# A change to a kernel

A Trainium2 kernel in Tile. Each change is traced through the code before it is run; then its result is given, and at the end why.

## The inputs

From the reference program:

~~~python
D_MODEL = 1024
BATCH = 1
SEQ = 512
DEPTH = 2
ROPE_THETA = 10000.0
NORM_EPS = 1e-6
Q_BLOCK = 128
NEG_INF = -1e30
N_BRANCHES = 3
DIFF_HEADS = 4
DIFF_HEAD_DIM = 64
DIFF_V_DIM = 2 * DIFF_HEAD_DIM
DIFF_WIDTH = DIFF_HEADS * DIFF_V_DIM
DIL_PATTERNS = ((128, 1), (512, 4), (2048, 16))
DIL_HEADS = 4
DIL_HEAD_DIM = 64
DIL_WIDTH = DIL_HEADS * DIL_HEAD_DIM
MLA_HEADS = 8
MLA_NOPE_DIM = 64
MLA_ROPE_DIM = 32
MLA_V_DIM = 64
MLA_Q_LORA = 768
MLA_KV_LORA = 256
MLA_WIDTH = MLA_HEADS * MLA_V_DIM
MLP_HIDDEN = 4 * D_MODEL
IN_COLS = (2 * DIFF_HEADS * 2 * DIFF_HEAD_DIM + DIFF_WIDTH
           + len(DIL_PATTERNS) * 3 * DIL_HEADS * DIL_HEAD_DIM
           + MLA_Q_LORA + MLA_KV_LORA + MLA_ROPE_DIM
           + N_BRANCHES * D_MODEL)
kernel_name = "hybrid_gated_diff_dilated_mla_encoder"
_drawn_inputs = setup_inputs
def setup_inputs(seed: int = 0) -> dict:
    key = jax.random.key(seed)
    ks = jax.random.split(key, 20)
    def nrm(k, shape, fan_in):
        return jax.random.normal(k, shape, jnp.float32) * (fan_in ** -0.5)
    def gain(k, shape):
        return 1.0 + 0.05 * jax.random.normal(k, shape, jnp.float32)
    return {
        "x": jax.random.normal(ks[0], (BATCH, SEQ, D_MODEL), jnp.float32),
        "w_in": nrm(ks[1], (DEPTH, D_MODEL, IN_COLS), D_MODEL),
        "b_gate": 0.01 * jax.random.normal(ks[2], (DEPTH, N_BRANCHES, D_MODEL), jnp.float32),
        "g_mix": gain(ks[3], (DEPTH, D_MODEL)),
        "diff_lambda": 0.1 * jax.random.normal(ks[4], (DEPTH, 4, DIFF_HEAD_DIM), jnp.float32),
        "g_diff": gain(ks[5], (DEPTH, DIFF_V_DIM)),
        "g_cq": gain(ks[6], (DEPTH, MLA_Q_LORA)),
        "g_ckv": gain(ks[7], (DEPTH, MLA_KV_LORA)),
        "w_uq": nrm(ks[8], (DEPTH, MLA_Q_LORA, MLA_HEADS * (MLA_NOPE_DIM + MLA_ROPE_DIM)), MLA_Q_LORA),
        "w_ukv": nrm(ks[9], (DEPTH, MLA_KV_LORA, MLA_HEADS * (MLA_NOPE_DIM + MLA_V_DIM)), MLA_KV_LORA),
        "w_o_diff": nrm(ks[10], (DEPTH, DIFF_WIDTH, D_MODEL), DIFF_WIDTH),
        "w_o_dil": nrm(ks[11], (DEPTH, DIL_WIDTH, D_MODEL), DIL_WIDTH),
        "w_o_mla": nrm(ks[12], (DEPTH, MLA_WIDTH, D_MODEL), MLA_WIDTH),
        "w_out": nrm(ks[13], (DEPTH, D_MODEL, D_MODEL), D_MODEL),
        "g_mlp": gain(ks[14], (DEPTH, D_MODEL)),
        "w_up": nrm(ks[15], (DEPTH, D_MODEL, MLP_HIDDEN), D_MODEL),
        "w_down": nrm(ks[16], (DEPTH, MLP_HIDDEN, D_MODEL), MLP_HIDDEN),
        "g_final": gain(ks[17], (D_MODEL,)),
    }
def setup_inputs(seed=0):
    import zlib
    import numpy as np
    out = dict(_drawn_inputs(seed))
    spreads = {}
    factors = {'b_gate': 8.0, 'g_cq': 8.0, 'g_ckv': 8.0}
    for name, (base, spread) in spreads.items():
        noise = np.random.default_rng([zlib.crc32(name.encode()), seed]).standard_normal(out[name].shape)
        drawn = base * np.exp(spread * noise) if base else spread * noise
        out[name] = jnp.asarray(drawn.astype(out[name].dtype))
    for name, factor in factors.items():
        out[name] = (out[name] * factor).astype(out[name].dtype)
    return out
~~~

## The kernel

This version passes the check below.

~~~python
import math
from contextlib import ExitStack
import concourse.bass as bass
import concourse.tile as tile
from concourse import mybir
from concourse._compat import with_exitstack
from concourse.masks import make_identity
F32 = mybir.dt.float32
F32R = mybir.dt.float32r
I32 = mybir.dt.int32
AF = mybir.ActivationFunctionType
OP = mybir.AluOpType
AX = mybir.AxisListType
PSUM = bass.MemoryType.PSUM
DRAM = bass.MemoryType.DRAM
S = 512
DM = 1024
KD = DM // 128
NL = 2
EPS = 1e-6
NEG = -1e30
LAY = {}
_o = 0
for _n, _w in ([("dq", 512), ("dk", 512), ("dv", 512)]
               + [(f"{t}{g}", 256) for g in range(3) for t in "qkv"]
               + [("cq", 768), ("ckv", 256), ("kr", 32)]
               + [(f"gate{i}", 1024) for i in range(3)]):
    LAY[_n] = _o
    _o += _w
IN_COLS = _o
def MARK(nc):
    def f(label):
        i = nc.cur_bb.bb.instructions
        MARKS.append((i[-1].name if len(i) else "", label))
    return f
MARKS = []
SEQS = ("mq0 mq1 mq2 dv0 mq3 du0 g20 g21 g22 g23",
        "du1 g24 y20 g25 y21 dv1 y22 g26 du2 y23 g27 y24 du3 y25 y26 y27 bv0 bv1 bs0 bo00 g00 g01",
        "bo01 g02 g03 y00 bv2 bs1 y01 g04 y02 bo10 g05 y03 g06 y04 bo11 g07 y05 y06 y07 g10 g11 g12 g13",
        "g14 y10 g15 y11 g16 y12 g17 y13 y14 y15 y16 y17")
@with_exitstack
def trunk(ctx, tc, x, w_in, b_gate, g_mix, diff_lambda, g_diff, g_cq, g_ckv, w_uq, w_ukv,
          w_o_diff, w_o_dil, w_o_mla, w_out, g_mlp, w_up, w_down, g_final,
          c_rope, c_mrope, c_mask0, c_mask12, out, stop=None, dbg=None):
    nc = tc.nc
    ten, act, dve = nc.tensor, nc.scalar, nc.vector
    if not tc.info.flags.auto_bufs:
        ctx.enter_context(tc.manual_schedule())
    BB = {} if tc.info.flags.auto_bufs else dict(bufs=1)
    cst = ctx.enter_context(tc.tile_pool(name="cst", bufs=1))
    sb = ctx.enter_context(tc.tile_pool(name="sb", **BB))
    ps = ctx.enter_context(tc.tile_pool(name="ps", **BB, space=PSUM))
    dr = ctx.enter_context(tc.tile_pool(name="dr", bufs=1, space=DRAM))
    BUFS = dict(co=8, qk=6, om=4, rx=2, t=5, v=4, pt=3, p=4, raw=2, wh=2, wl=2)
    cnt = [0]
    FIX = dict(t=6,pt=3,qk=8)
    mark = MARK(nc)
    AB = tc.info.flags.auto_bufs
    def T(tag, shape=None, dt=F32):
        cnt[0] += 1
        if shape is None:
            shape = dict(t=[128, S], th=[128, S], o=[128, S], p=[128, S], pd=[128, 1024], raw=[128, 2048]).get(tag, [128, 2, S])
        return sb.tile(shape, dt, name=f"{tag}_{cnt[0]}", tag=tag, **({} if AB and tag not in FIX else dict(bufs=FIX[tag])))
    def H(tag):
        return T(tag, [128, 2, S], F32R)
    def small(n, dt=F32):
        cnt[0] += 1
        return sb.tile([128, n], dt, name=f"sm_{cnt[0]}", tag=f"sm{n}", **({} if AB else dict(bufs=4)))
    def P(tag, shape=(128, S)):
        cnt[0] += 1
        return ps.tile(list(shape), F32, name=f"ps_{tag}{cnt[0]}", tag=tag,
                       bufs=dict(mm=4, s=2, tp=1, av=1)[tag])
    def dma(dst, src):
        return nc.sync.dma_start(dst, src)
    def copy(dst, src, scale=1.0):
        return act.activation(dst, src, AF.Copy, scale=scale)
    big = cst.tile([128, 2824], F32, name="big")
    CR = big[:, 0:1024].rearrange("p (a n) -> p a n", a=2)
    R = big[:, 1024:1536]
    mask0 = big[:, 1536:2432]
    mask12 = big[:, 2432:2688].rearrange("p (g k) -> p g k", g=2)
    ident = big[:, 2688:2816]
    ones = big[:, 2816:2817]
    make_identity(nc, ident)
    dve.memset(ones, 1.0)
    dma(mask0, c_mask0)
    dma(mask12, c_mask12.rearrange("p (g k) -> p g k", g=2))
    def load(src, shape):
        n = 1
        for d in shape:
            n *= d
        r = T("raw")
        v = r[:, :n]
        if len(shape) == 2:
            v = v.rearrange("p (k n) -> p k n", n=shape[1])
        elif len(shape) == 3:
            v = v.rearrange("p (k a n) -> p k a n", a=shape[1], n=shape[2])
        nc.gpsimd.dma_start(v, src)
        return v
    def wview(w, k0, kc, c0, n):
        return w[k0 * 128:(k0 + kc) * 128, c0:c0 + n].rearrange("(k p) n -> p k n", p=128)
    def split(src, kc, n, pieces=None):
        wh = T("wh", [128, 1024], F32R)
        wl = T("wl", [128, 1024], F32R)
        if pieces is None:
            pieces = [(src, lambda w: w[:, :kc * n].rearrange("p (k n) -> p k n", n=n))]
        for s_, f in pieces:
            copy(f(wh), s_)
            dve.tensor_sub(f(wl), s_, f(wh))
        v = [w[:, :kc * n].rearrange("p (k n) -> p k n", n=n) for w in (wh, wl)]
        return v[0], v[1]
    def mm3(o, wh, wl, acts, c0=0, m=128, first=True, last=True, kw=0):
        n = len(acts)
        for k in range(n):
            lh = wh[:, kw + k, c0:c0 + m]
            ll = wl[:, kw + k, c0:c0 + m]
            ten.matmul(o, lh, acts[k][:, 0], start=first and k == 0, stop=False)
            ten.matmul(o, lh, acts[k][:, 1], start=False, stop=False)
            ten.matmul(o, ll, acts[k][:, 0], start=False, stop=last and k == n - 1)
    def hilo(dst, src):
        copy(dst[:, 0], src)
        dve.tensor_sub(dst[:, 1], src, dst[:, 0])
    def rsqrt(v, n):
        y = small(n, I32)
        dve.tensor_scalar(y, v.bitcast(I32), 1, None, op0=OP.arith_shift_right)
        f = small(n)
        dve.tensor_scalar(f.bitcast(I32), y, -1, 0x5f3759df, op0=OP.mult, op1=OP.add)
        for _ in range(3):
            t = small(n)
            dve.tensor_mul(t, f, f)
            dve.tensor_mul(t, t, v)
            dve.tensor_scalar(t, t, -0.5, 1.5, op0=OP.mult, op1=OP.add)
            g = small(n)
            dve.tensor_mul(g, f, t)
            f = g
        return f
    def token_sums(acc):
        p = P("tp")
        for j in range(4):
            ten.matmul(p[:, j:j + 1], acc[:, 128 * j:128 * j + 128], ones, start=True, stop=True)
        return p[:, 0:4]
    def spread(st):
        p = P("tp")
        for j in range(4):
            ten.transpose(p[:, 128 * j:128 * j + 128], st[:, j:j + 1].to_broadcast([128, 128]), ident)
        return p
    dcnt = [0]
    def dump(ap):
        if dbg is not None:
            dma(dbg[dcnt[0]], ap)
            dcnt[0] += 1
    xs = dr.tile([128, KD, S], F32, name="xs")
    hall = cst.tile([128, KD, 2, S], F32R, name="hall")
    h = [hall[:, k] for k in range(KD)]
    class Norm:
        def __init__(self, gvec):
            self.g = gvec
            self.acc = None
        def chunk(self, k, xk):
            self.split(k, xk)
            self.sq(xk)
        def split(self, k, xk):
            g = self.g[:, k:k + 1]
            copy(h[k][:, 0], xk, scale=g)
            dve.scalar_tensor_tensor(h[k][:, 1], xk, g, h[k][:, 0], OP.mult, OP.subtract)
        def sq(self, xk):
            if self.acc is None:
                self.acc = sb.tile([128, S], F32, name=f"acc{cnt[0]}", tag="acc", bufs=1)
                act.activation(self.acc, xk, AF.Square)
            else:
                t = T("t")
                act.activation(t, xk, AF.Square)
                dve.tensor_add(self.acc, self.acc, t)
        def stat(self, d, tag):
            p = token_sums(self.acc)
            v = small(4)
            dve.tensor_scalar(v, p, 1.0 / d, EPS, op0=OP.mult, op1=OP.add)
            y = rsqrt(v, 4)
            o = sb.tile([128, 4], F32, name=f"{tag}{cnt[0]}", tag=tag, bufs=2)
            dve.tensor_copy(o, y)
            return o
    def vec(src, n, tag):
        cnt[0] += 1
        t = sb.tile([128, n], F32, name=f"{tag}{cnt[0]}", tag=tag, bufs=2)
        dma(t, src.rearrange("(k p) -> p k", p=128))
        return t
    xr = x[0].rearrange("(p r) d -> r p d", r=4)
    xin = [T("v", [128, 2, S]) for _ in range(4)]
    for a in range(2):
        for r in range(4):
            dma(xin[r][:, a], xr[r][:, S * a:S * a + S])
    norm = Norm(vec(g_mix[0], KD, "gv"))
    xt = []
    for k in range(KD):
        p = P("mm")
        for r in range(4):
            ten.transpose(p[:, 128 * r:128 * r + 128], xin[r][:, k // 4, 128 * (k % 4):128 * (k % 4) + 128], ident)
        if k % 2 == 0:
            xp = T("co", [128, 2, S])
        xt.append(xp[:, k % 2])
        copy(xt[k], p)
        norm.split(k, xt[k])
    for k in range(KD):
        dma(xs[:, k], xt[k])
        norm.sq(xt[k])
    def layer(l, norm):
        mark("start")
        lam_init = 0.8 - 0.6 * math.exp(-0.3 * l)
        W = w_in[l]
        gcq = vec(g_cq[l], 6, "gcq")
        gckv = vec(g_ckv[l], 2, "gckv")
        gd = vec(g_diff[l], 1, "gd")
        dve.tensor_scalar(gd, gd, 1.0 - lam_init, None, op0=OP.mult)
        gmlp = vec(g_mlp[l], KD, "gv")
        bg = sb.tile([128, 3, KD], F32, name=f"bg{l}", tag="bg", bufs=2)
        dma(bg, b_gate[l].rearrange("i (k p) -> p i k", p=128))
        dve.tensor_scalar(bg, bg, 0.5, None, op0=OP.mult)
        dl = T("t")
        dma(dl[:, :256], bass.AP(tensor=diff_lambda.tensor, offset=diff_lambda.offset + l * 256,
                                 ap=[[0, 128], [1, 256]]))
        l2 = small(2)
        for i in range(2):
            dve.tensor_tensor_reduce(dl[:, 256 + 64 * i:320 + 64 * i], dl[:, 128 * i:128 * i + 64],
                                     dl[:, 128 * i + 64:128 * i + 128], 1.0, 0.0, OP.mult, OP.add,
                                     accum_out=l2[:, i:i + 1])
        le = small(2)
        act.activation(le, l2, AF.Exp)
        nlam = sb.tile([128, 1], F32, name=f"nlam{l}", tag="nlam", bufs=2)
        dve.tensor_sub(nlam, le[:, 1:2], le[:, 0:1])
        dve.tensor_scalar(nlam, nlam, -lam_init, None, op0=OP.add)
        Rt = norm.stat(DM, "Rt")
        rp = spread(Rt)
        dma(CR, c_rope.rearrange("p (a n) -> p a n", a=2))
        copy(R, rp)
        for a in range(2):
            dve.tensor_mul(CR[:, a], CR[:, a], rp)
        mark("lat")
        def latent(name, n, g):
            nk = n // 128
            raws = []
            nm = Norm(None)
            for c in range(0, n, 256):
                rw = load(wview(W, 0, 8, LAY[name] + c, 256), [8, 256])
                ct = T("qk", [128, 2, S])
                for i in range(2):
                    wh, wl = split(rw[:, :, 128 * i:128 * i + 128], 8, 128)
                    p = P("mm")
                    mm3(p, wh, wl, h)
                    copy(ct[:, i], p)
                    nm.sq(p)
                    raws.append(ct[:, i])
            pt = token_sums(nm.acc)
            r2 = small(4)
            dve.tensor_mul(r2, Rt, Rt)
            v = small(4)
            dve.tensor_mul(v, pt, r2)
            dve.tensor_scalar(v, v, 1.0 / n, EPS, op0=OP.mult, op1=OP.add)
            y = rsqrt(v, 4)
            f = small(4)
            dve.tensor_mul(f, y, Rt)
            fp = spread(f)
            res = []
            for k in range(nk):
                t = T("t")
                dve.scalar_tensor_tensor(t, raws[k], g[:, k:k + 1], fp, OP.mult, OP.mult)
                c = H("co")
                hilo(c, t)
                res.append(c)
            return res
        mark("ckv")
        ckv = latent("ckv", 256, gckv)
        mark("kr")
        mro = [T("t"), T("t")]
        for a in range(2):
            dma(mro[a], c_mrope[:, a * S:(a + 1) * S])
        rw = load(wview(W, 0, 8, LAY["kr"], 32), [8, 32])
        wh = T("wh", [128, 1024], F32R)
        wl = T("wl", [128, 1024], F32R)
        whv, wlv = (w[:, :512].rearrange("p (k n) -> p k n", n=64) for w in (wh, wl))
        for a in range(2):
            z = whv[:, :, 32 * a:32 * a + 32]
            dve.memset(whv[:, :, 32 * a + 16:32 * a + 32].bitcast(F32), 0.0)
            dve.memset(wlv[:, :, 32 * a + 16:32 * a + 32].bitcast(F32), 0.0)
            copy(whv[:, :, 32 * a:32 * a + 16], rw[:, :, 16 * a:16 * a + 16])
            dve.tensor_sub(wlv[:, :, 32 * a:32 * a + 16], rw[:, :, 16 * a:16 * a + 16],
                           whv[:, :, 32 * a:32 * a + 16])
        p = P("mm")
        mm3(p[:64], whv, wlv, h, m=64)
        for a in range(2):
            dve.tensor_mul(mro[a][:64], mro[a][:64], R[:64])
        t1, t2 = T("t"), T("t")
        dve.tensor_mul(t1[:64], p[:64], mro[0][:64])
        dve.tensor_mul(t2[0:32], p[32:64], mro[1][32:64])
        dve.tensor_mul(t2[32:64], p[0:32], mro[1][0:32])
        dve.tensor_sub(t1[0:32], t1[0:32], t2[0:32])
        dve.tensor_add(t1[32:64], t1[32:64], t2[32:64])
        kr = H("rx")
        copy(kr[:64, 0], t1[:64])
        dve.tensor_sub(kr[:64, 1], t1[:64], kr[:64, 0])
        krd = dr.tile([32, 2, S], F32, name=f"krd{l}")
        dma(krd[0:16], kr.bitcast(F32)[0:16])
        dma(krd[16:32], kr.bitcast(F32)[32:48])
        mark("cq")
        cq = latent("cq", 768, gcq)
        mark("KV")
        rw = load(wview(w_ukv[l], 0, 2, 0, 1024), [2, 8, 128])
        pk = [(rw[:, :, :, 0:64], lambda w: w.rearrange("p (k h d) -> p k h d", h=8, d=64))]
        khw, klw = split(None, 2, 512, pk)
        knope = []
        kdr = dr.tile([8, 64, 2, S], F32, name=f"kdr{l}")
        for pr in range(4):
            p = P("mm")
            mm3(p, khw, klw, ckv, c0=128 * pr)
            t = H("rx")
            copy(t[:, 0], p)
            dve.tensor_sub(t[:, 1], p, t[:, 0])
            dma(kdr[2 * pr:2 * pr + 2], t.bitcast(F32))
        pv = [(rw[:, :, :, 64:128], lambda w: w.rearrange("p (k h d) -> p k h d", h=8, d=64))]
        vhw, vlw = split(None, 2, 512, pv)
        V = [H("v").rearrange("p a (b c) -> p (a b) c", c=256) for _ in range(4)]
        def vwrite(dst, src, scale=None):
            for hd in range(2):
                hi, lo = (0, 64) if hd == 0 else (192, 128)
                s_ = src[:, 64 * hd:64 * hd + 64]
                if scale is None:
                    copy(dst[:, hi:hi + 64], s_)
                    dve.tensor_sub(dst[:, lo:lo + 64], s_, dst[:, hi:hi + 64])
                else:
                    copy(dst[:, hi:hi + 64], s_, scale=scale)
                    dve.scalar_tensor_tensor(dst[:, lo:lo + 64], s_, scale, dst[:, hi:hi + 64],
                                             OP.mult, OP.subtract)
        def vproj(o, wh, wl, acts, b, n, first=True, last=True):
            for k in range(len(acts)):
                a0 = acts[k][:, 0, 128 * b:128 * b + 128]
                a1 = acts[k][:, 1, 128 * b:128 * b + 128]
                st = first and k == 0
                en = last and k == len(acts) - 1
                ten.matmul(o, a0, wh[:, k, :n], start=st, stop=False)
                ten.matmul(o, a0, wl[:, k, :n], start=False, stop=False)
                ten.matmul(o, a1, wh[:, k, :n], start=False, stop=en)
        for b in range(4):
            p = P("mm")
            vproj(p, vhw, vlw, ckv, b, 512)
            for pr in range(4):
                vwrite(V[pr][:, b], p[:, 128 * pr:128 * pr + 128])
        mark("rq")
        mrq = [T("t"), T("t")]
        for a in range(2):
            dma(mrq[a], c_mrope[:, a * S:(a + 1) * S])
        wq4 = w_uq[l].rearrange("(k p) (h d) -> p k h d", p=128, d=96)
        rw = T("raw")[:, :1536].rearrange("p (k h d) -> p k h d", h=8, d=32)
        for k in range(6):
            dma(rw[:, k], wq4[:, k, :, 64:96])
        xp = []
        for a in range(2):
            pc = [(rw[:, :, :, 16 * a:16 * a + 16],
                   lambda w: w[:, :768].rearrange("p (k h d) -> p k h d", h=8, d=16))]
            wh, wl = split(None, 6, 128, pc)
            p = P("mm")
            mm3(p, wh, wl, cq)
            xp.append(p)
        def rope(x1, x2, c, s):
            ta, tb = T("t"), T("t")
            dve.tensor_mul(ta, x1, c)
            dve.tensor_mul(tb, x2, s)
            dve.tensor_sub(ta, ta, tb)
            r1 = H("rx")
            hilo(r1, ta)
            ta, tb = T("t"), T("t")
            dve.tensor_mul(ta, x2, c)
            dve.tensor_mul(tb, x1, s)
            dve.tensor_add(ta, ta, tb)
            r2 = H("rx")
            hilo(r2, ta)
            return r1, r2
        r1, r2 = rope(xp[0], xp[1], mrq[0], mrq[1])
        rqd = dr.tile([8, 2, 16, 2, S], F32, name=f"rqd{l}")
        dma(rqd[:, 0], r1.bitcast(F32))
        dma(rqd[:, 1], r2.bitcast(F32))
        def mla_q(pr):
            rw = load(None, [6, 128]) if False else None
            rw = T("raw")[:, :768].rearrange("p (k h d) -> p k h d", h=2, d=64)
            for i in range(2):
                dma(rw[:, :, i], wq4[:, :, 2 * pr + i, 0:64])
            wh, wl = split(rw.rearrange("p k h d -> p k (h d)"), 6, 128)
            p = P("mm")
            mm3(p, wh, wl, cq)
            t = H("rx")
            copy(t[:, 0], p)
            dve.tensor_sub(t[:, 1], p, t[:, 0])
            heads = []
            for i in range(2):
                hd = 2 * pr + i
                qq, kk = H("qk"), H("qk")
                dma(qq.bitcast(F32)[0:64], t.bitcast(F32)[64 * i:64 * i + 64])
                dma(qq.bitcast(F32)[64:96], rqd[hd].rearrange("a d b n -> (a d) b n"))
                dma(kk.bitcast(F32)[0:64], kdr[hd])
                dma(kk.bitcast(F32)[64:96], krd)
                heads.append((qq, kk))
            return heads
        def transposed(blocks):
            p = P("tp")
            for i, s_ in enumerate(blocks):
                ten.transpose(p[:, 128 * i:128 * i + 128], s_, ident)
            t = H("pt")
            copy(t[:, 0], p)
            dve.tensor_sub(t[:, 1], p, t[:, 0])
            return t
        def av_head(av, i, O):
            t = T("t")
            r, o = (slice(0, 64), slice(64, 128)) if i == 0 else (slice(64, 128), slice(0, 64))
            copy(t[r], av[o])
            dve.tensor_add(t[r], t[r], av[r])
            copy(O[r, 0], t[r])
            dve.tensor_sub(O[r, 1], t[r], O[r, 0])
        def softmax_block(sp, n, scale, tgt):
            m = small(1)
            dve.reduce_max(m, sp, axis=AX.X)
            dve.tensor_scalar(m, m, -scale, None, op0=OP.mult)
            lsum = small(1)
            act.activation(tgt, sp, AF.Exp, bias=m, scale=scale, accum_out=lsum)
            return lsum
        def av_dense(av, V, vs, pb, hf, last=True):
            for kp in range(2):
                t = transposed([pb[j][:, 128 * (2 * kp + kj):128 * (2 * kp + kj) + 128]
                                for kj in range(2) for j in range(2)])
                for kj in range(2):
                    for u in range(2):
                        ten.matmul(av[:, 256 * hf:256 * hf + 256], V[:, 2 * kp + kj, vs],
                                   t[:, u, 256 * kj:256 * kj + 256],
                                   start=kp == 0 and kj == 0 and u == 0,
                                   stop=last and kp == 1 and kj == 1 and u == 1)
        def mla_half(pr, i, heads, O, hf, st):
            sc = 96 ** -0.5
            qq, kk = heads[i]
            if hf == 0:
                st["av"] = P("av")
            av = st["av"]
            pb = []
            for b in (2 * hf, 2 * hf + 1):
                sp = P("s")
                q0 = qq[:96, 0, 128 * b:128 * b + 128]
                q1 = qq[:96, 1, 128 * b:128 * b + 128]
                ten.matmul(sp, q0, kk[:96, 0], start=True, stop=False)
                ten.matmul(sp, q0, kk[:96, 1], start=False, stop=False)
                ten.matmul(sp, q1, kk[:96, 0], start=False, stop=True)
                pp = T("p")
                ls = softmax_block(sp, S, sc, pp)
                rl = small(1)
                dve.reciprocal(rl, ls)
                dve.tensor_scalar(pp, pp, rl, None, op0=OP.mult)
                pb.append(pp)
            av_dense(av, V[pr], slice(128 * i, 128 * i + 128), pb, hf)
            if hf == 1:
                av_head(av, i, O)
        def qk_unit(cols):
            rw = T("raw").rearrange("p (k c d) -> p k c d", c=4, d=64)
            if cols[1] == cols[0] + 64 and cols[3] == cols[2] + 64:
                for i in range(2):
                    dma(rw[:, :, 2 * i:2 * i + 2].rearrange("p k c d -> p k (c d)"),
                        wview(W, 0, 8, cols[2 * i], 128))
            else:
                for i in range(4):
                    dma(rw[:, :, i], wview(W, 0, 8, cols[i], 64))
            xp = []
            for a in range(2):
                pc = [(rw[:, :, :, 32 * a:32 * a + 32].rearrange("p k c d -> p (k c) d"),
                       lambda w: w.rearrange("p (k d) -> p k d", d=32))]
                wh, wl = split(None, 8, 128, pc)
                p = P("mm")
                mm3(p, wh, wl, h)
                xp.append(p)
            rr = rope(xp[0], xp[1], CR[:, 0], CR[:, 1])
            q2 = H("qk")
            kks = []
            for i in range(2):
                kk = H("qk")
                for a in range(2):
                    src = rr[a].bitcast(F32)
                    for u in range(2):
                        dma(q2.bitcast(F32)[64 * u + 32 * a:64 * u + 32 * a + 32, i],
                            src[32 * i:32 * i + 32, u])
                        dma(kk.bitcast(F32)[64 * u + 32 * a:64 * u + 32 * a + 32],
                            src[64 + 32 * i:96 + 32 * i])
                kks.append(kk)
            return q2, kks
        def diff_v(hp):
            rw = load(wview(W, 0, 8, LAY["dv"] + 256 * hp, 256), [8, 256])
            VH, VL = (H("v").rearrange("p a (b c) -> p (a b) c", c=256) for _ in range(2))
            ws = [split(rw[:, 4 * i:4 * i + 4], 4, 256) for i in range(2)]
            for b in range(4):
                p = P("mm")
                for i in range(2):
                    vproj(p[:, :256], ws[i][0], ws[i][1], h[4 * i:4 * i + 4], b, 256,
                          first=i == 0, last=i == 1)
                copy(VH[:, b], p[:, :256], scale=Rt[:, b:b + 1])
                dve.scalar_tensor_tensor(VL[:, b], p[:, :256], Rt[:, b:b + 1], VH[:, b],
                                         OP.mult, OP.subtract)
            return VH, VL
        def diff_half(hd, unit, Vh, Vl, O, hf, st):
            q2, kks = unit
            sc = 64 ** -0.5
            if hf == 0:
                st["o"] = T("o")
                st["s"] = sb.tile([128, 4], F32, name=f"sinv{cnt[0]}", tag="sinv", bufs=2)
            o, sinv = st["o"], st["s"]
            vc = 128 * (hd % 2)
            if True:
                av = P("av", [128, 2, 256])
                pb = []
                for b in (2 * hf, 2 * hf + 1):
                    pp, ls = [], []
                    for i in range(2):
                        sp = P("s")
                        qb = q2[:, i, 128 * b:128 * b + 128]
                        ten.matmul(sp, qb, kks[i][:, 0], start=True, stop=False)
                        ten.matmul(sp, qb, kks[i][:, 1], start=False, stop=True)
                        t = T("p")
                        ls.append(softmax_block(sp, S, sc, t))
                        pp.append(t)
                    dve.reciprocal(sinv[:, b:b + 1], ls[0])
                    c = small(1)
                    dve.reciprocal(c, ls[1])
                    dve.tensor_mul(c, c, ls[0])
                    dve.tensor_mul(c, c, nlam)
                    dve.scalar_tensor_tensor(pp[0], pp[1], c, pp[0], OP.mult, OP.add)
                    pb.append(pp[0])
                for kp in range(2):
                    t = transposed([pb[j][:, 128 * (2 * kp + kj):128 * (2 * kp + kj) + 128]
                                    for kj in range(2) for j in range(2)])
                    for kj in range(2):
                        kc = 2 * kp + kj
                        a0 = t[:, 0, 256 * kj:256 * kj + 256]
                        a1 = t[:, 1, 256 * kj:256 * kj + 256]
                        ten.matmul(av[:, 0], Vh[:, kc, vc:vc + 128], a0, start=kc == 0, stop=False)
                        ten.matmul(av[:, 0], Vh[:, kc, vc:vc + 128], a1, start=False, stop=False)
                        ten.matmul(av[:, 0], Vl[:, kc, vc:vc + 128], a0, start=False, stop=kc == 3)
                copy(o[:, 256 * hf:256 * hf + 256], av[:, 0])
            if hf == 0:
                return
            sq = T("t")
            act.activation(sq, o, AF.Square)
            pt = token_sums(sq)
            s2 = small(4)
            dve.tensor_mul(s2, sinv, sinv)
            v = small(4)
            dve.tensor_mul(v, pt, s2)
            dve.tensor_scalar(v, v, 1.0 / 128, EPS, op0=OP.mult, op1=OP.add)
            y = rsqrt(v, 4)
            f = small(4)
            dve.tensor_mul(f, y, sinv)
            fp = spread(f)
            dve.scalar_tensor_tensor(sq, o, gd, fp, OP.mult, OP.mult)
            hilo(O, sq)
        def dil_v(parts, VT):
            rw = T("raw").rearrange("p (k c) -> p k c", c=256)
            for i, (g, pr) in enumerate(parts):
                dma(rw[:, :, 128 * i:128 * i + 128], wview(W, 0, 8, LAY[f"v{g}"] + 128 * pr, 128))
            ws = [split(rw[:, 4 * i:4 * i + 4], 4, 256) for i in range(2)]
            for q in parts:
                VT[q] = H("v").rearrange("p a (b c) -> p (a b) c", c=256)
            for b in range(4):
                p = P("mm")
                for i in range(2):
                    vproj(p[:, :256], ws[i][0], ws[i][1], h[4 * i:4 * i + 4], b, 256,
                          first=i == 0, last=i == 1)
                for i, q in enumerate(parts):
                    vwrite(VT[q][:, b], p[:, 128 * i:128 * i + 128], scale=Rt[:, b:b + 1])
        def dil_half(hs, VT, pr, i, O, hf, st):
            sc = 64 ** -0.5
            vs = slice(128 * i, 128 * i + 128)
            av = P("av", [128, 2, 2, 128])
            if True:
                pb = []
                for b in (2 * hf, 2 * hf + 1):
                    bs = slice(128 * b, 128 * b + 128)
                    s0 = P("s")
                    q, kk = hs[0]
                    ten.matmul(s0, q[:, bs], kk[:, 0], start=True, stop=False)
                    ten.matmul(s0, q[:, bs], kk[:, 1], start=False, stop=True)
                    s1 = P("s", [128, 2, 2, 128])
                    for g in (1, 2):
                        q, kk = hs[g]
                        ten.matmul(s1[:, g - 1], q[:, bs], kk[:, :, bs], start=True, stop=True)
                    pd = T("pd")
                    pp = pd[:, :768]
                    m = small(2)
                    dve.tensor_tensor_reduce(pp[:, :S], s0, mask0[:, 128 * (3 - b):128 * (3 - b) + S],
                                             1.0, -3e38, OP.add, OP.max, accum_out=m[:, 0:1])
                    t = pd[:, 768:].rearrange("p (g k) -> p g k", g=2)
                    dve.tensor_add(t, s1[:, :, 1], mask12)
                    dve.tensor_tensor_reduce(pp[:, S:].rearrange("p (g k) -> p g k", g=2), s1[:, :, 0], t,
                                             1.0, -3e38, OP.add, OP.max, accum_out=m[:, 1:2])
                    mm = small(1)
                    dve.tensor_max(mm, m[:, 0:1], m[:, 1:2])
                    dve.tensor_scalar(mm, mm, -sc, None, op0=OP.mult)
                    ls = small(1)
                    act.activation(pp, pp, AF.Exp, bias=mm, scale=sc, accum_out=ls)
                    rl = small(1)
                    dve.reciprocal(rl, ls)
                    dve.tensor_scalar(pp, pp, rl, None, op0=OP.mult)
                    pb.append(pp)
                t = transposed([pb[j][:, S + 128 * g:S + 128 * g + 128] for g in range(2) for j in range(2)])
                for g in range(2):
                    for j in range(2):
                        c = 256 * g + 128 * j
                        ten.matmul(av[:, j], VT[1 + g, pr][:, 2 * hf + j, vs], t[:, :, c:c + 128],
                                   start=g == 0 and j == 0, stop=False)
                for kp in range(2):
                    t = transposed([pb[j][:, 128 * (2 * kp + kj):128 * (2 * kp + kj) + 128]
                                    for kj in range(2) for j in range(2)])
                    for kj in range(2):
                        for u in range(2):
                            ten.matmul(av[:, :, 0], VT[0, pr][:, 2 * kp + kj, vs], t[:, u, 256 * kj:256 * kj + 256],
                                       start=False, stop=kp == 1 and kj == 1 and u == 1)
            t = T("t")[:, :256].rearrange("p (j q) -> p j q", j=2)
            r, o = (slice(0, 64), slice(64, 128)) if i == 0 else (slice(64, 128), slice(0, 64))
            copy(t[r], av[o, :, 0])
            dve.tensor_add(t[r], t[r], av[r, :, 0])
            dve.tensor_add(t[r], t[r], av[r, :, 1])
            qs = slice(256 * hf, 256 * hf + 256)
            hi, lo = (O[r, u, qs].rearrange("p (j q) -> p j q", j=2) for u in range(2))
            copy(hi, t[r])
            dve.tensor_sub(lo, t[r], hi)
        th, accs, merged, held = {}, {}, {}, {}
        def gate(br, m):
            if m % 2 == 0:
                held["g"] = load(wview(W, 0, 8, LAY[f"gate{br}"] + 128 * m, 256), [8, 256])
            wh, wl = split(held["g"][:, :, 128 * (m % 2):128 * (m % 2) + 128], 8, 128)
            pg = P("mm")
            mm3(pg, wh, wl, h)
            t = T("th")
            dve.tensor_mul(t, pg, R)
            act.activation(t, t, AF.Tanh, bias=bg[:, br, m:m + 1], scale=0.5)
            th[br, m] = t
        def ymerge(br, wo, Os, m):
            Os = [Os[k] for k in sorted(Os)]
            kc = len(Os)
            n = min(1024 // kc, 512)
            if 128 * m % n == 0:
                held["y"] = split(load(wview(wo[l], 0, kc, 128 * m, n), [kc, n]), kc, n)
            py = P("mm")
            mm3(py, *held["y"], Os, c0=128 * m % n)
            t = th.pop((br, m))
            if br == 2:
                if m % 2 == 0:
                    held["a"] = T("co")
                accs[m] = held["a"][:, m % 2]
                dve.scalar_tensor_tensor(accs[m], t, 1.0, py, OP.add, OP.mult)
            else:
                dve.scalar_tensor_tensor(t, t, 1.0, py, OP.add, OP.mult)
                dve.tensor_add(accs[m], accs[m], t)
            if br == 1:
                mg = H("qk" if m < 6 else "om")
                copy(mg[:, 0], accs[m], scale=0.5)
                dve.scalar_tensor_tensor(mg[:, 1], accs[m], 0.5, mg[:, 0], OP.mult, OP.subtract)
                merged[m] = mg
        A = []
        hq, O_mla, O_diff, O_dil, DV, DU, VT, hs = {}, {}, {}, {}, {}, {}, {}, {}
        def a_item(cost, needs, fn):
            A.append((cost, needs, fn))
        def put(d, k, fn):
            def go():
                d[k] = fn()
            return go
        def mla_step(pr, i, hf, st):
            def go():
                if pr not in O_mla:
                    O_mla[pr] = H("om")
                mla_half(pr, i, hq[pr], O_mla[pr], hf, st)
            return go
        def diff_step(hd, hf, st):
            def go():
                if hf == 0:
                    O_diff[hd] = H("co")
                diff_half(hd, DU[hd], *DV[hd // 2], O_diff[hd], hf, st)
            return go
        def dil_step(pr, i, hf, st):
            def go():
                if pr not in O_dil:
                    O_dil[pr] = H("om")
                dil_half(hs[pr, i], VT, pr, i, O_dil[pr], hf, st)
            return go
        def diff_unit(hd):
            c = 128 * hd
            return qk_unit([LAY["dq"] + c, LAY["dq"] + c + 64, LAY["dk"] + c, LAY["dk"] + c + 64])
        def dil_own(pr, i):
            def go():
                c = 128 * pr + 64 * i
                q2, kks = qk_unit([LAY["q0"] + c, LAY["q1"] + c, LAY["k0"] + c, LAY["k1"] + c])
                for g in range(2):
                    hs.setdefault((pr, i), [None] * 3)[g] = (q2[:, g], kks[g])
            return go
        def dil_shared(pr):
            def go():
                c = 128 * pr
                q2, kks = qk_unit([LAY["q2"] + c, LAY["q2"] + c + 64, LAY["k2"] + c, LAY["k2"] + c + 64])
                for i in range(2):
                    hs.setdefault((pr, i), [None] * 3)[2] = (q2[:, i], kks[i])
            return go
        a = a_item
        def bind(f, *x):
            return lambda: f(*x)
        for pr in range(4):
            for i in range(2):
                st = {}
                for hf in range(2):
                    a(1.0, [f"mq{pr}"], mla_step(pr, i, hf, st))
        for hd in range(4):
            st = {}
            for hf in range(2):
                a(2.2, [f"dv{hd // 2}", f"du{hd}"], diff_step(hd, hf, st))
        for pr in range(2):
            for i in range(2):
                st = {}
                for hf in range(2):
                    a(2.2, ["bv1" if pr == 0 else "bv2", f"bs{pr}", f"bo{pr}{i}"], dil_step(pr, i, hf, st))
        g = {br: [(f"g{br}{m}", 1.0, bind(gate, br, m)) for m in range(8)] for br in range(3)}
        y = {br: [(f"y{br}{m}", c, bind(ymerge, br, wo, Os, m)) for m in range(8)]
             for br, wo, Os, c in ((0, w_o_diff, O_diff, .5), (2, w_o_mla, O_mla, .5), (1, w_o_dil, O_dil, .25))}
        dv = [(f"dv{p}", 2.0, put(DV, p, bind(diff_v, p))) for p in range(2)]
        du = [(f"du{p}", 2.0, put(DU, p, bind(diff_unit, p))) for p in range(4)]
        mq = [(f"mq{p}", 1.0, put(hq, p, bind(mla_q, p))) for p in range(4)]
        bv = [("bv0", 2.0, bind(dil_v, [(0, 0), (1, 0)], VT)), ("bv1", 2.0, bind(dil_v, [(2, 0), (2, 1)], VT)),
              ("bv2", 2.0, bind(dil_v, [(0, 1), (1, 1)], VT))]
        bs = [(f"bs{p}", 2.0, dil_shared(p)) for p in range(2)]
        bo = {(p, i): (f"bo{p}{i}", 2.0, dil_own(p, i)) for p in range(2) for i in range(2)}
        item = {it[0]: it for br in range(3) for it in g[br] + y[br]}
        for it in dv + du + mq + bv + bs + list(bo.values()):
            item[it[0]] = it
        seqs = [[item[n] for n in q.split()] for q in SEQS]
        def run(items, feed):
            ta, tb = sum(x[0] for x in items), sum(x[1] for x in feed)
            ca = cb = 0.0
            feed = list(feed)
            while items or feed:
                if items and (not feed or cb * ta >= tb * ca):
                    cost, needs, fn = items.pop(0)
                    while not set(needs) <= emitted:
                        n, c, f = feed.pop(0)
                        mark(n)
                        f()
                        cb += c
                        emitted.add(n)
                    mark("A")
                    fn()
                    ca += cost
                else:
                    n, c, f = feed.pop(0)
                    mark(n)
                    f()
                    cb += c
                    emitted.add(n)
        emitted = set()
        run(A[:16], seqs[0])
        run(A[16:24], seqs[1])
        run(A[24:], seqs[2])
        run([], seqs[3])
        merged = [merged[m] for m in range(KD)]
        for o in merged:
            dump(o.bitcast(F32))
        mark("wout")
        xt = []
        for i in range(4):
            t = T("co", [128, 2, S])
            d = dma(t, xs[:, 2 * i:2 * i + 2])
            xt += [t[:, 0], t[:, 1]]
        n2 = Norm(gmlp)
        for mp in range(4):
            rw = load(wview(w_out[l], 0, 8, 256 * mp, 256), [8, 256])
            for i in range(2):
                m = 2 * mp + i
                wh, wl = split(rw[:, :, 128 * i:128 * i + 128], 8, 128)
                p = P("mm")
                mm3(p, wh, wl, merged)
                dve.tensor_add(xt[m], xt[m], p)
                n2.chunk(m, xt[m])
        for i in range(4):
            dump(xt[2 * i])
        mark("mlp")
        last = l == NL - 1
        nn = Norm(vec(g_final if last else g_mix[l + 1], KD, "gv"))
        R2 = None
        for hf in range(2):
            us = []
            for jp in range(8):
                rw = load(wview(w_up[l], 0, 8, 2048 * hf + 256 * jp, 256), [8, 256])
                for i in range(2):
                    wh, wl = split(rw[:, :, 128 * i:128 * i + 128], 8, 128)
                    p = P("mm")
                    mm3(p, wh, wl, h)
                    t = T("t")
                    act.activation(t, p, AF.Relu)
                    dve.scalar_tensor_tensor(t, p, 0.0, t, OP.max, OP.mult)
                    n = len(us)
                    u = H("co" if n < 4 else "qk" if n < 10 else "om" if n < 14 else "v")
                    hilo(u, t)
                    us.append(u)
                if hf == 0 and jp == 0:
                    Rt2 = n2.stat(DM, "Rt")
                    sq = small(4)
                    dve.tensor_mul(sq, Rt2, Rt2)
                    R2 = R
                    copy(R2, spread(sq))
            for mp in range(4):
                ws = []
                pp = [P("mm"), P("mm")]
                for q in range(2):
                    rw = load(wview(w_down[l], 16 * hf + 8 * q, 8, 256 * mp, 256), [8, 256])
                    for i in range(2):
                        wh, wl = split(rw[:, :, 128 * i:128 * i + 128], 8, 128)
                        mm3(pp[i], wh, wl, us[8 * q:8 * q + 8], first=q == 0, last=q == 1)
                for i in range(2):
                    m = 2 * mp + i
                    t = T("t")
                    dve.tensor_mul(t, pp[i], R2)
                    dve.tensor_add(xt[m], xt[m], t)
                    if hf == 1:
                        if last:
                            nn.sq(xt[m])
                        else:
                            dma(xs[:, m], xt[m])
                            nn.chunk(m, xt[m])
        return nn, xt
    for l in range(NL):
        norm, xt = layer(l, norm)
    Rt = norm.stat(DM, "Rt")
    for k in range(KD):
        copy(xt[k], xt[k], scale=norm.g[:, k:k + 1])
    orow = out[0].rearrange("(p r) d -> r p d", r=4)
    for r in range(4):
        ot = T("v", [128, 2, S])
        for q in range(2):
            p = P("mm")
            for k in range(4):
                ten.transpose(p[:, 128 * k:128 * k + 128], xt[4 * q + k][:, 128 * r:128 * r + 128], ident)
            if q == 0:
                copy(ot[:, q], p, scale=Rt[:, r:r + 1])
            else:
                dve.tensor_scalar(ot[:, q], p, Rt[:, r:r + 1], None, op0=OP.mult)
            dma(orow[r][:, S * q:S * q + S], ot[:, q])
_INS = ["x", "w_in", "b_gate", "g_mix", "diff_lambda", "g_diff", "g_cq", "g_ckv", "w_uq", "w_ukv",
        "w_o_diff", "w_o_dil", "w_o_mla", "w_out", "g_mlp", "w_up", "w_down", "g_final"]
_OUTS = [((1, 512, 1024), "float32")]
def _constants():
    import numpy as np
    j = np.arange(S)
    t = 4 * (j % 128) + j // 128
    def table(half, rep):
        inv = np.float32(10000.0) ** (-np.arange(half, dtype=np.float32) / np.float32(half))
        ang = t.astype(np.float32)[None, :] * inv.astype(np.float32)[:, None]
        cs = np.concatenate([np.cos(ang.astype(np.float64)), np.sin(ang.astype(np.float64))], axis=1)
        return np.tile(cs.astype(np.float32), (rep, 1))
    p = np.arange(128)
    m0 = np.concatenate([np.where(np.abs(4 * (p[:, None] - p[None, :]) + 3 - s) <= 64, 0.0, NEG)
                         for s in range(7)], axis=1).astype(np.float32)
    m1 = np.where(np.abs(p[:, None] - p[None, :]) <= 64, 0.0, NEG)
    m2 = np.where(p[:, None] % 4 == p[None, :] % 4, 0.0, NEG)
    return dict(c_rope=table(32, 4), c_mrope=table(16, 8), c_mask0=m0,
                c_mask12=np.concatenate([m1, m2], axis=1).astype(np.float32))
def kernel(**inputs):
    import numpy as _np
    import concourse.bacc as _bacc
    import concourse.tile as _tile
    from concourse import mybir as _mybir
    from concourse.bass_utils import run_bass_kernel_spmd as _run
    nc = _bacc.Bacc("TRN2", target_bir_lowering=False, num_devices=1)
    arrays, args = {}, []
    given = {n: _np.ascontiguousarray(inputs[n]) for n in _INS}
    given.update(_constants())
    for name, a in given.items():
        arrays[f"in_{name}_dram"] = a
        args.append(nc.dram_tensor(f"in_{name}_dram", a.shape, _mybir.dt.from_np(a.dtype), kind="ExternalInput").ap())
    for i, (shape, dtype) in enumerate(_OUTS):
        dt = _mybir.dt.from_np(_np.dtype(dtype))
        args.append(nc.dram_tensor(f"out_{i}_dram", shape, dt, kind="ExternalOutput").ap())
    with _tile.TileContext(nc, auto_bufs=True) as tc:
        trunk(tc, *args)
    r = _run(nc, [arrays], core_ids=[0])
    got = tuple(r.results[0][f"out_{i}_dram"] for i in range(len(_OUTS)))
    return got[0]
~~~

## The check

Each version is built for the chip and then run in the instruction-level simulator with its race detector on. The run must end, and the outputs must be finite and agree with the reference within bounds. A version can fail by a data race, a semaphore race, a deadlock, NaN or inf, wrong values, a read of memory that it has not written, or a refusal by the build. The simulator fills memory that was never written with NaN and refuses most reads of bytes that still belong to an earlier tile. Tile gives a tile its slot at its first write; tiles of one tag take their slots in the order in which the code first writes them, while other ready work may be reordered; a deadlock over slots is found when the kernel is built.

## Change 1, to the kernel above

~~~diff
--- before.py
+++ after.py
@@ -83,8 +83,6 @@
     ones = big[:, 2816:2817]
     make_identity(nc, ident)
     dve.memset(ones, 1.0)
-    dma(mask0, c_mask0)
-    dma(mask12, c_mask12.rearrange("p (g k) -> p g k", g=2))
     def load(src, shape):
         n = 1
         for d in shape:
~~~

### Trace

1. The diff has one hunk. It removes two DMAs on the sync queue: `dma(mask0, c_mask0)`, which fills `big[:, 1536:2432]` (896 fp32 columns), and `dma(mask12, ...)`, which fills `big[:, 2432:2688]` (256 columns). The views `mask0` and `mask12` stay defined. No pool tag, shape, PSUM bank or hand-written semaphore changes.

2. Remaining writers of `big`. `CR` is columns 0:1024, written by `dma(CR, c_rope...)` and `dve.tensor_mul(CR[:, a], ...)`. `R` is 1024:1536, written by `copy(R, rp)` and, through `R2 = R`, by `copy(R2, spread(sq))`. `ident` is 2688:2816, written by `make_identity(nc, ident)`. `ones` is 2816:2817, written by the memset. Could any of these cover 1536:2688? `CR` ends at 1024 and `R` ends at 1536; `ident` starts at 2688. None reaches the range, unless `make_identity` writes outside its argument, which nothing printed suggests. `c_mask0` and `c_mask12` occur elsewhere only in the signature and in `_constants`, so no later load exists.

3. Readers. `dil_half` holds `dve.tensor_tensor_reduce(pp[:, :S], s0, mask0[:, 128 * (3 - b):128 * (3 - b) + S], ...)`. For b=0 the slice is mask columns 384:896, that is `big` 1920:2432. For b=1 it is 256:768; for b=2, 128:640; for b=3, 0:512, that is `big` 1536:2048. The largest end is 896, inside the view, so no read is out of bounds, yet every column read is one without a writer. `dve.tensor_add(t, s1[:, :, 1], mask12)` reads `big` 2432:2688, equally without a writer.

4. Is `dil_half` reached? `SEQS` supplies `bv1 bs0 bo00`, and `A` has 4·2·2 = 16 mla steps, 4·2 = 8 diff steps, then 2·2·2 = 8 dilated steps. `run(A[24:], seqs[2])` executes the eight dilated steps in each of the two layers. `stop` and `dbg` do not gate it. The first reader in program order is layer 0, pr=0, i=0, hf=0, b=0.

5. Does another failure come earlier? Slot order and deadlock: `big` is a single tile of the `cst` pool and gets its slot at its first write, the one inside `make_identity`; it still has writers, so the allocation proceeds. Removing two DMAs takes away only edges to `dil_half`, and Tile generates the waits from the accesses, so no wait is left for an increment that has gone. The `c_mask0` and `c_mask12` DRAM inputs remain declared but unread; nothing printed makes an unused input a refusal.

6. Would the build refuse a read of a partially written tile? `big` has other writers over disjoint columns. A tile with no writer at all would lack a slot, but that is not the case here. No builder check for unwritten regions is printed, so the build is taken to go through.

7. Does an earlier tile's ownership matter? `cst` has bufs=1 and `big` and `hall` are its only tiles, both alive for the whole kernel. Bytes 1536·4 = 6144 to 2688·4 = 10752 of `big` per partition have belonged to no earlier tile, so they hold the simulator's NaN fill instead of stale data.

8. What the read gives. The DVE add over `s0` and `mask0` would take 512 NaN columns in every row; the max would then feed `m`, and `act.activation(pp, pp, AF.Exp, bias=mm, ...)` would carry it to `ls`, `rl`, `O_dil` and the merge. The question is whether the failure is named as an unwritten read or as NaN. The fill is NaN, and the stated refusal concerns bytes that still belong to an earlier tile. Bytes in a live tile with its own slot are not another tile's; the access is allowed and delivers NaN. The symptom met at that instruction is therefore NaN in a DVE operand, with the unwritten read as its cause.

9. Could finite wrong values result instead? That would need finite values in the mask region, whereas the memory starts as NaN. A missing mask as zeros would have given unmasked dilated attention; this does not apply. Nor is it a race: no write remains to race with.

10. Weighing. A certain fault exists on every schedule: `mask0` and `mask12` are read in layer 0 without any writer. Build and deadlock candidates close in steps 5 and 6, the race candidate in step 9. Between the two namings, the never-written memory is filled with NaN and no ownership rule is broken, so the forecast is that NaN turns up at the first masked score of the dilated branch, with a report as an uninitialised read the close alternative.

Verdict before the run: it produces NaN or inf (chance of passing: 1 in 100).

### Result

The version read memory that it had not written, or went out of bounds.

~~~text
RuntimeError: Attempt to read data for sbuf tensor big_66 (id: 6) accessed memory that's uninitialized
~~~

## Why change 1 failed

Another version passed the same check. Against the failing version:

~~~diff
--- before.py
+++ after.py
@@ -301,6 +301,9 @@
         mark("cq")
         cq = latent("cq", 768, gcq)
         mark("KV")
+        if l == 0:
+            dma(mask0, c_mask0)
+            dma(mask12, c_mask12.rearrange("p (g k) -> p g k", g=2))
         rw = load(wview(w_ukv[l], 0, 2, 0, 1024), [2, 8, 128])
         pk = [(rw[:, :, :, 0:64], lambda w: w.rearrange("p (k h d) -> p k h d", h=8, d=64))]
         khw, klw = split(None, 2, 512, pk)
~~~

The change removes `dma(mask0, c_mask0)` and `dma(mask12, ...)`, the only writers of `big[:, 1536:2688]`. The remaining printed writers cover `CR` and `R` (0:1536), `ident` (2688:2816) and `ones` (2816:2817). In layer 0, `dil_half` still reads `mask0[:, 128 * (3 - b):128 * (3 - b) + S]`, which for b=0 is `big` columns 1920:2432, and `dve.tensor_add(t, s1[:, :, 1], mask12)` reads 2432:2688.

The message names `big_66` but not the reading instruction; the masked reduce of the first dilated step is likely the first, the `mask12` add being the other candidate. The deciding rule comes from the message: a DVE read of never-written SBUF bytes in a live tile is itself refused.

The three added lines in the `KV` section restore both loads. They run once, at `l == 0`, and are traced ahead of every dilated step. `big` sits in the `cst` pool with `bufs=1`, and no later printed write touches the mask columns, so layer 1 can reuse them. This cures the fault rather than silencing the check.

A chip would be harmed too (not run): the code never transfers the masks, so leftover SBUF contents would be added to the dilated scores in place of 0 and -1e30.

The trace in hindsight. The cause was found, but the forecast was not right: it named NaN, while the run ended at the uninitialised read. Steps 2 to 4 decided the cause; their column ranges and the 16, 8 and 8 item counts recount correctly.

Step 8 is false in "the access is allowed and delivers NaN" and in "The symptom met at that instruction is therefore NaN in a DVE operand": the message shows the access refused. Step 10 repeats this in "NaN turns up at the first masked score". Both rested on a guess that only another tile's bytes are refused.

The result settles the doubt of step 6: the failure is reported as a data read, not as a build refusal. The trace named no second fault.

To carry over. When a change removes loads into column ranges of a shared constant tile, check each range for a remaining writer before its first reader; writes to other columns do not initialise it, and this simulator reports an unwritten DVE read itself.
